# A change to a kernel

A Trainium2 kernel in raw Bass. Each change is traced through the code before it is run; then its result is given, and at the end why.

## The inputs

From the reference program:

~~~python
D_MODEL = 1024
BATCH = 1
SEQ = 256
DEPTH = 2
D_FF = 2816
RWKV_HEADS = 8
RWKV_HEAD_DIM = 64
RWKV_WIDTH = RWKV_HEADS * RWKV_HEAD_DIM
RWKV_DECAY_RANK = 32
RWKV_A_RANK = 32
RWKV_GATE_RANK = 96
MLSTM_HEADS = 4
MLSTM_HEAD_DIM = 128
MLSTM_WIDTH = MLSTM_HEADS * MLSTM_HEAD_DIM
MLSTM_CONV = 4
MLSTM_CHUNK = 128
RWKV_COLS = 3 * RWKV_WIDTH + RWKV_DECAY_RANK + RWKV_A_RANK + RWKV_GATE_RANK
MLSTM_COLS = 4 * MLSTM_WIDTH + 2 * MLSTM_HEADS
GATE_COLS = 2 * D_MODEL
N_IN = RWKV_COLS + MLSTM_COLS + GATE_COLS
RMS_EPS = 1e-6
RWKV_GN_EPS = 64e-5
MLSTM_NORM_EPS = 1e-5
L2_EPS = 1e-12
kernel_name = 'hybrid_rwkv7_mlstm_macaron_adaln'
~~~

The reference program's inputs, by name, type and shape:

~~~text
x: float32 [1, 256, 1024]
c: float32 [1, 1024]
ada_w: float32 [2, 1024, 9216]
ada_b: float32 [2, 9216]
norm_g: float32 [2, 3, 1024]
ffn_w_in: float32 [2, 2, 1024, 5632]
ffn_w_out: float32 [2, 2, 2816, 1024]
mix_w_in: float32 [2, 1024, 5800]
rwkv_mu: float32 [2, 1696]
rwkv_w0: float32 [2, 512]
rwkv_w_up: float32 [2, 32, 512]
rwkv_a0: float32 [2, 512]
rwkv_a_up: float32 [2, 32, 512]
rwkv_g_up: float32 [2, 96, 512]
rwkv_k_k: float32 [2, 512]
rwkv_k_a: float32 [2, 512]
rwkv_r_k: float32 [2, 8, 64]
rwkv_ln_g: float32 [2, 512]
rwkv_ln_b: float32 [2, 512]
mlstm_conv_w: float32 [2, 4, 1024]
mlstm_conv_b: float32 [2, 1024]
mlstm_gate_b: float32 [2, 8]
mlstm_ln_g: float32 [2, 512]
branch_w_rwkv: float32 [2, 512, 1024]
branch_w_mlstm: float32 [2, 512, 1024]
mix_w_out: float32 [2, 1024, 1024]
final_g: float32 [1024]
~~~

## The kernel

This version passes the check below. Parts that the changes do not touch are left out, as marked.

~~~python
from contextlib import ExitStack
import numpy as np
import concourse.bass as bass
from concourse import mybir
F32 = mybir.dt.float32
ALU = mybir.AluOpType
ACT = mybir.ActivationFunctionType
AXX = mybir.AxisListType.X
P = 128
D = 1024
KT = D // P
T = 256
# ... lines 13 to 15 left out
NC = FF // P
# ... lines 17 to 19 left out
SLOT = 3 * D
# ... lines 21 to 46 left out
N_PROJ = len(PROJ)
U_GATES = NC + N_PROJ
# ... lines 49 to 57 left out
    last, places, held, had = [-1] * RING_CELLS, [], [], []
# ... lines 59 to 81 left out
def pair_before(label, buffers):
    i, at = PAIR_NAMES.index(label), 2 if buffers else 1
    return next((PAIR_NAMES[n] for n in reversed(range(i)) if PAIRS[n][at] == PAIRS[i][at]), None)
# ... lines 85 to 98 stand in the diff
UNITS = 4
def ada_blocks(l, half):
    if half == 0:
# ... lines 102 to 121 left out
    before, done = 0.0, []
# ... lines 123 to 145 left out
    def step(self, label=None, layer=None):
        self.count += 1
        if label is not None:
            key = (self.layer if layer is None else layer, label)
            assert key not in self.labels, key
            self.labels[key] = self.count
        return self.sem, 1
    def close(self):
        self.numbers[self.name] = self.labels
    def at(self, l, label):
        if self.known is None:
            return self.sem, 1
        return self.sem, self.known[(l, label)]
    def last(self, l=None):
        return self.sem, self.count
def trunk(nc, numbers, x_in, c_in, ada_w, ada_b, norm_g, ffn_w_in, ffn_w_out, mix_w_in, rwkv_mu, rwkv_w0,
          rwkv_w_up, rwkv_a0, rwkv_a_up, rwkv_g_up, rwkv_k_k, rwkv_k_a, rwkv_r_k, rwkv_ln_g, rwkv_ln_b,
          conv_w, conv_b, gate_b, mlstm_ln_g, branch_r, branch_m, w_out, final_g, out):
    with ExitStack() as ctx:
# ... lines 165 to 168 left out
        def view(flat, *shape):
            names = "abcd"[:len(shape)]
            return flat.rearrange("p (" + " ".join(names) + ") -> p " + " ".join(names),
                                  **dict(zip(names, shape)))
        x = sb("x", [P, KT, T])
        xn = sb("xn", [P, TT, D])
        hT = sb("hT", [P, KT, T])
        ring = sb("ring", [P, RING_CELLS * 1024])
        ada_stage = sb("ada_stage", [P, 2, 4, BLOCK])
        ada_acc = sb("ada_acc", [P, 2, BLOCK])
        ada_turn = sb("ada_turn", [P, BLOCK])
# ... lines 180 to 220 left out
        arena = sb("arena", [P, 16128])
        taken = [0]
        t_sums = view(y_both[:, :, :].rearrange("p a b -> p (a b)"), 4, 4, P)
        def carve(*shape):
            size = int(np.prod(shape))
            flat = arena[:, taken[0]:taken[0] + size]
# ... lines 227 to 282 left out
        ada_first = view(arena[:, 2048:2048 + 6 * 4 * BLOCK], 6, 4, BLOCK)
        out_sums = view(arena[:, 6144:6144 + 3 * 2048], 3, 4, 4, P)
        merged_sums = view(arena[:, 3072:5120], 4, 4, P)
        final_diag = view(raw[:, :, :].rearrange("p a b -> p (a b)")[:, 0:D], KT, P)
# ... lines 287 to 293 stand in the diff
        y_tmp = layer_sets[0][0][2]
        branch_gates = view(ada_stage[:, :, :, :].rearrange("p a b c -> p (a b c)"), KT, 2, T)
        merged = view(xn[:, :, :].rearrange("p a b -> p (a b)"), KT, T)
        yn_r = xn[:, :, 0:512]
        yn_m = xn[:, :, 512:1024]
        ps = ctx.enter_context(nc.psum_tensor("ps", [P, 8, 512], F32))
        def quad(b):
            return view(ps[:, b, :], 4, P)
        def duo(b):
            return view(ps[:, b, :], 2, T)
        slot_full = [sem(f"slot_full{s}") for s in range(FULLS)]
        slot_free = sem("slot_free")
# ... lines 306 to 325 left out
        PE = Steps("pe_done", numbers, sem("pe_done"))
        DV = Steps("dve_done", numbers, sem("dve_done"))
        AC = Steps("act_done", numbers, sem("act_done"))
        PO = Steps("pool_done", numbers, sem("pool_done"))
        def slot(l, use, size=SLOT):
            at = 1024 * RING[l * USES + use][0]
            return ring[:, at:at + size]
# ... lines 333 to 336 left out
        def landed(l, use):
            u = l * USES + use
            return full_of(l, use), 16 * sum(FILL[n % USES] for n in range(u % FULLS, u + 1, FULLS))
        def tile_weights(l, place):
            b, at = place
            return view(slot(l, NC + b, 8 * WIDE[b]), 8, WIDE[b])[:, :, at:at + P]
        def pair_weights(l, label):
            _, _, _, top, bottom = PAIRS[PAIR_NAMES.index(label)]
            if bottom is None:
# ... lines 346 to 351 stand in the diff
            if label == "gates 1":
                return in_parts, in_parts[:, 3, :]
# ... lines 354 to 379 left out
        def _(sp):
            waited = [0]
            def room(l, use):
                u, before = l * USES + use, RING[l * USES + use][1]
                if before >= 0:
                    sp.wait_ge(slot_free, before + 1)
# ... lines 386 to 412 left out
            for l in range(DEPTH):
# ... lines 414 to 423 left out
                for ct in range(KT):
                    use = U_GATES + ct
                    room(l, use)
                    for n, col in enumerate((C_GR, C_GM)):
                        sp.dma_start(view(slot(l, use, 2048), 2, 8, P)[:, n],
                                     win[:, :, col + ct * P:col + ct * P + P]).then_inc(full_of(l, use), 16)
# ... lines 430 to 452 left out
        def _(po):
# ... lines 454 to 485 left out
            po.tensor_tensor(view(quarters_of[:, :], NH, 32), ident[:, 64:68].unsqueeze(2).broadcast_to([P, NH, 32]),
                             ident[:, 96:100].unsqueeze(2).broadcast_to([P, NH, 32]), ALU.add).then_inc(*PO.step())
# ... lines 488 to 517 left out
            for l in range(DEPTH):
                for half in range(2):
                    if half:
                        po.wait_ge(*PE.at(l, "num"))
                        po.memset(xf[32:64, :, 0:32], 0.0).then_inc(*PO.step())
                        po.memset(xf[96:128, :, 0:32], 0.0).then_inc(*PO.step(f"xf {l}"))
                    for n, (layer, col) in enumerate(ada_blocks(l, half)):
                        for h in range(UNITS):
                            v = ADA_BEFORE[l, half] * UNITS + n * UNITS + h
                            po.wait_ge(ada_done, 4 * (v + 1) if v < 2 else 16 + 2 * (v - 1))
                            if v == 0:
                                po.wait_ge(*landed(0, up_use(0, 1)))
# ... lines 530 to 534 left out
        def _(ac):
            def act(out_, in_, func, label=None, **kw):
                nc.scalar.activation(out_, in_, func, **kw).then_inc(*AC.step(label))
# ... lines 538 to 559 left out
            def ffn(l, half, before):
                nc.scalar.preload_act_table(ACT.Silu)
                for s in range(STEPS):
# ... lines 563 to 586 left out
                    nc.scalar.activation(part[:, 0, :], ps[:, bank_x, 0:256], ACT.Copy).then_inc(x_copied, 1)
# ... lines 588 to 590 left out
                    nc.scalar.activation(part[:, 1, :], ps[:, bank_x, 0:256], ACT.Copy).then_inc(x_copied, 1)
                    ac.wait_ge(z_products, 2 * i + 1)
                    nc.scalar.activation(part[:, 2, :], ps[:, bank_z, 0:256], ACT.Copy).then_inc(z_copied, 1)
                    ac.wait_ge(x_products, 3 * i + 3)
                    nc.scalar.activation(part[:, 3, :], ps[:, bank_x, 0:256], ACT.Copy).then_inc(x_copied, 1)
# ... lines 596 to 645 left out
            for l in range(DEPTH):
# ... lines 647 to 652 left out
                def raw_tiles(first, bank, label):
                    ac.wait_ge(*PE.at(l, label))
                    act(raw[:, first:first + 2, 1:T + 1], duo(bank), ACT.Copy, label)
                def conv_tiles(first, bank, label):
                    ac.wait_ge(*PE.at(l, label))
                    act(conv_in[:, first:first + 2, 3:T + 3], duo(bank), ACT.Copy, label)
                def first_of(label):
                    bank = PAIRS[PAIR_NAMES.index(label)][1]
                    ac.wait_ge(*PE.at(l, f"{label} bank"))
# ... lines 662 to 673 stand in the diff
                    for n, (dst, rows) in enumerate(((sw, RB_W0), (aa, RB_A0))):
                        for q in range(2):
                            p = 2 * g + q
                            act(dst[:, q, :], duo(6 + n)[:, q, :], ACT.Sigmoid, f"sigmoids {g}" if n and q else None,
# ... lines 678 to 743 left out
                for b in range(2):
                    ac.wait_ge(*PE.at(l, f"state {b}"))
                    act(c_aug[:, 2 * b:2 * b + 2, :], duo(4 + b)[:, :, 0:129], ACT.Copy, f"state {b}")
                ac.wait_ge(*PE.at(l, "o 1"))
                act(sig_o[:, 2:4, :], duo(1), ACT.Sigmoid, "o 1")
                first_of("gates 0")
                ac.wait_ge(*DV.at(l, "m variance"))
# ... lines 751 to 759 stand in the diff
                    act(dst[:, :, 0:64], view(ps[:, 0, :], 8, 64), ACT.Copy)
                    act(dst[64:128, :, 64:128], view(ps[0:64, 1, :], 8, 64), ACT.Copy)
                    act(dst[0:64, :, 64:128], view(ps[64:128, 1, :], 8, 64), ACT.Copy, f"turned {name}")
                def copied(label, bank):
                    ac.wait_ge(*PE.at(l, label))
                    act(px[:, 0], view(ps[:, bank, :], 16, 32), ACT.Copy, label)
                def power(label):
                    ac.wait_ge(*PE.at(l, label))
                    for g in range(2):
# ... lines 769 to 791 stand in the diff
                    act(az[:, 8 * g:8 * g + 8, 0:64], view(ps[:, g, :], 8, 64), ACT.Copy, "turned a" if g else None)
                ac.wait_ge(*PE.at(l, "xo"))
                act(xf[0:32, :, 32:64], view(ps[0:32, 2, :], 16, 32), ACT.Copy, "xo")
                for h in range(2):
# ... lines 796 to 815 stand in the diff
                        ac.wait_ge(*DV.at(l, f"out parts {p - 1}"))
                    act(out_parts[:, 7, :], ps[:, 2 * p, 0:P], ACT.Copy, f"out first {p}")
# ... lines 818 to 840 left out
        def _(dv):
            V = nc.vector
            def link(l, ins, label=None):
                ins.then_inc(*DV.step(label))
                dv.wait_ge(*DV.last(l))
            def free(ins, label=None):
                ins.then_inc(*DV.step(label))
# ... lines 848 to 962 left out
            def ffn_down(l, half):
                t_sums_of(l, half, 1)
                for p in range(PAIRS_FF - 2):
                    dv.wait_ge(*PE.at(l, f"sums read {half} {p}"))
# ... lines 967 to 996 left out
            def residual(l, half, name):
# ... lines 998 to 1016 left out
                dv.wait_ge(*PE.at(l, f"sums read {half} {PAIRS_FF - 1}"))
# ... lines 1018 to 1023 left out
            def token_sums(l, name):
                dv.wait_ge(*PO.at(None, "constants"))
                x11, x12, x21, x22 = (hT[:, k:k + 4, t:t + P] for k in (0, 4) for t in (0, P))
                t1, t2, t3, t4 = (t_sums[:, n] for n in range(4))
                for k in (0, 1, 2, 4, 6):
                    dv.wait_ge(*AC.at(l, f"hT {name} {k}"))
                dv.wait_ge(*DV.at(l, f"hT {name} 7"))
                done = t_sums_done(l, name)
                V.tensor_tensor(t1, x12, x11, ALU.subtract).then_inc(t_summed, 1)
                V.tensor_tensor(t3, x22, x12, ALU.subtract).then_inc(t_summed, 1)
                dv.wait_ge(t_summed, done - 3)
                V.tensor_tensor(t2, x22, t1, ALU.subtract).then_inc(t_summed, 1)
                dv.wait_ge(t_summed, done - 1)
                V.tensor_tensor(t4, x21, t2, ALU.subtract).then_inc(t_summed, 1)
            def weight_sums(l, half, p, late):
# ... lines 1039 to 1042 left out
                a11, a12, a21, a22 = (w[:, k:k + 4, g, :] for g in range(2) for k in (0, 4))
                s1, s2, s3, s4 = (w_sums[:, p % 2, n] for n in range(4))
                if not late:
                    dv.wait_ge(*landed(l, up_use(half, p)))
                    V.tensor_tensor(s1, a21, a22, ALU.add).then_inc(w_summed, 1)
                    V.tensor_tensor(s3, a11, a21, ALU.subtract).then_inc(w_summed, 1)
                    return
                dv.wait_ge(w_summed, done + 1)
                V.tensor_tensor(s2, s1, a11, ALU.subtract).then_inc(w_summed, 1)
                dv.wait_ge(w_summed, done + 3)
                V.tensor_tensor(s4, a12, s2, ALU.subtract).then_inc(w_summed, 1)
            def down_sums(l, half, p):
                done = 4 * SUMS_BEFORE[l, half, "down", p]
                w = down_weights(l, half, p)
                a11, a21, a12, a22 = (w[:, c, d] for c in range(2) for d in range(2))
                s1, s2, s3, s4 = (d_sums[:, p % 2, n] for n in range(4))
                dv.wait_ge(*landed(l, down_use(half, p)))
                V.tensor_tensor(s1, a21, a22, ALU.add).then_inc(w_summed, 1)
                V.tensor_tensor(s3, a11, a21, ALU.subtract).then_inc(w_summed, 1)
                dv.wait_ge(w_summed, done + 1)
                V.tensor_tensor(s2, s1, a11, ALU.subtract).then_inc(w_summed, 1)
                dv.wait_ge(w_summed, done + 3)
                V.tensor_tensor(s4, a12, s2, ALU.subtract).then_inc(w_summed, 1)
            def t_sums_of(l, half, batch):
# ... lines 1067 to 1069 left out
                if batch == 2:
                    dv.wait_ge(slot_free, l * USES + down_use(half, 2) + 1)
# ... lines 1072 to 1074 left out
                t1, t2, t3, t4 = (dst[:, :, n, :] for n in range(4))
                done = t_hid_done(l, half, first)
                V.tensor_tensor(t1, b12, b11, ALU.subtract).then_inc(h_summed, 1)
                V.tensor_tensor(t3, b22, b12, ALU.subtract).then_inc(h_summed, 1)
                dv.wait_ge(h_summed, done - 3)
                V.tensor_tensor(t2, b22, t1, ALU.subtract).then_inc(h_summed, 1)
                dv.wait_ge(h_summed, done - 1)
                V.tensor_tensor(t4, b21, t2, ALU.subtract).then_inc(h_summed, 1)
# ... lines 1083 to 1163 left out
            for l in range(DEPTH):
# ... lines 1165 to 1180 left out
                sets = layer_sets[l]
                def shift(cur, prev, mu, dst, label, scratch):
                    link(l, V.tensor_tensor(scratch, prev, cur, ALU.subtract))
# ... lines 1184 to 1190 stand in the diff
                    free(V.tensor_tensor(t1, x12, x11, ALU.subtract), "in t1")
                    free(V.tensor_tensor(t3, x22, x12, ALU.subtract))
                    dv.wait_ge(*DV.at(l, "in t1"))
                    link(l, V.tensor_tensor(t2, x22, t1, ALU.subtract))
                    free(V.tensor_tensor(t4, x21, t2, ALU.subtract), "in t sums")
                def pair(label, dst):
                    bank = PAIRS[PAIR_NAMES.index(label)][1]
                    sums, first = parts_of(label)
                    both = view(ps[:, bank:bank + 2, :].rearrange("p a b -> p (a b)"), 8, P)
# ... lines 1200 to 1210 left out
                def pair_sums(label):
# ... lines 1212 to 1214 left out
                    for use in pair_uses(label):
                        dv.wait_ge(*landed(l, use))
                    a, b = pair_weights(l, label)
                    a11, a12, a21, a22 = a[:, 0:4, :], a[:, 4:8, :], b[:, 0:4, :], b[:, 4:8, :]
                    s1, s2, s3, s4 = (in_sums[:, buffer, n] for n in range(4))
                    dv.wait_ge(*DV.last(l))
                    free(V.tensor_tensor(s1, a21, a22, ALU.add), f"s1 {label}")
                    free(V.tensor_tensor(s3, a11, a21, ALU.subtract))
# ... lines 1223 to 1228 stand in the diff
                    if label is not None:
                        dv.wait_ge(*AC.at(l, label))
                    for i in (first, first + 1):
# ... lines 1232 to 1249 left out
                def prep_first(g):
# ... lines 1251 to 1253 left out
                    if g:
                        dv.wait_ge(slot_free, HELD_BEFORE[l] + 1)
# ... lines 1256 to 1365 left out
                dv.wait_ge(*PE.at(l, "num"))
                num = ps[:, 4:8, :].rearrange("p a (b c) -> p (a b) c", b=2)
# ... lines 1368 to 1373 left out
                for c in range(2):
                    free(V.tensor_tensor(ym4[:, c], num[:, 4 * c:4 * c + 4, 0:128],
                                         stat[:, 2, 4 * c:4 * c + 4].unsqueeze(2).broadcast_to([P, 4, P]),
                                         ALU.mult), "num read" if c else None)
# ... lines 1378 to 1385 stand in the diff
                        dv.wait_ge(*AC.at(l, "o 1"))
                    free(V.scalar_tensor_tensor(y_m[:, h, :], duo(4 + h // 2)[:, h % 2, :],
# ... lines 1388 to 1397 left out
                def flat(a):
# ... lines 1399 to 1414 left out
                def masked_mk(g):
                    dv.wait_ge(*PE.at(l, f"kr {g}"))
                    for h in range(2):
                        free(V.tensor_tensor(mk[:, 8 * g + h:8 * g + 8:2, :], view(ps[:, 4 + h, :], 4, P),
                                             mask_t[:, 1:3, :].rearrange("p m n -> p (m n)").unsqueeze(1)
                                             .broadcast_to([P, 4, P]), ALU.mult), f"kr {g}" if h else None)
                dv.wait_ge(*PE.at(l, "n"))
                masked(px[:, 0], "n16", 0)
                dv.wait_ge(*DV.last(l))
                flipped("nt16", pt, px[:, 0])
# ... lines 1425 to 1451 stand in the diff
                                         mask_t[:, 0, :].unsqueeze(1).broadcast_to([P, 8, 64]), ALU.mult),
                         "mrb" if h else None)
# ... lines 1454 to 1459 stand in the diff
                free(V.tensor_tensor(by_chunk(gt_s), ps[:, 2:4, 0:256].rearrange("p c (q n) -> p c q n", q=4),
                                     by_chunk(diag), ALU.add), "gt")
                dv.wait_ge(*PE.at(l, "qt"))
                for g in range(2):
                    free(V.tensor_tensor(qt[:, 4 * g:4 * g + 4].rearrange("p e (c n) -> p c e n", c=2),
# ... lines 1465 to 1476 stand in the diff
                link(l, V.tensor_copy(y_q[:, :, :, 1], view(ps[:, 5, :], 2, 4, 64)), "y")
                y_heads = yn_r.rearrange("p a (b c) -> p a b c", b=8)
# ... lines 1479 to 1490 left out
                t1, t2, t3, t4 = (merged_sums[:, n] for n in range(4))
                def out_weight_sums(p):
                    use = U_OUT + p
                    w = view(slot(l, use, 2048), 8, 2, P)
                    a11, a12, a21, a22 = (w[:, k:k + 4, g, :] for g in range(2) for k in (0, 4))
                    s1, s2, s3, s4 = (out_sums[:, p, n] for n in range(4))
                    dv.wait_ge(*landed(l, use))
                    free(V.tensor_tensor(s1, a21, a22, ALU.add), f"out s1 {p}")
                    free(V.tensor_tensor(s3, a11, a21, ALU.subtract), f"out s3 {p}")
                    dv.wait_ge(*DV.at(l, f"out s1 {p}"))
# ... lines 1501 to 1523 left out
                for p in range(3):
                    both = view(ps[:, 2 * p:2 * p + 2, :].rearrange("p a b -> p (a b)"), 8, P)
# ... lines 1526 to 1563 left out
        def _(pe):
            def mm(out_, lhsT, rhs, start=True, stop=True, **kw):
                return nc.tensor.matmul(out_, lhsT, rhs, start=start, stop=stop, **kw)
# ... lines 1567 to 1575 left out
            def ahead(l, name, w0, w1, w2):
                pe.wait_ge(*DV.at(l, f"factors {name}"))
                for n, w in enumerate((w0, w1, w2)):
                    for k in range(KT):
# ... lines 1580 to 1588 left out
                        if n == k == 0:
                            last.then_inc(slot_free, 1)
                return last
            def hT_ready(l, name, k):
                pe.wait_ge(*(AC if k in (0, 1, 2, 4, 6) else DV).at(l, f"hT {name} {k}"))
# ... lines 1594 to 1605 left out
            def ffn(l, half, name, before):
                n0 = steps_before(l, half)
                owed = [False]
                def used(ins, k):
                    if k == 0 and owed[0]:
                        ins.then_inc(slot_free, 1)
                        owed[0] = False
                def up(s):
                    w = up_weights(l, half, 0)
                    if s == 0:
                        pe.wait_ge(*landed(l, up_use(half, 0)))
# ... lines 1617 to 1628 left out
                def up_pair(p):
                    w = up_weights(l, half, p)
                    x11, x12, x21, x22 = (lambda j, k=k, t=t: hT[:, k + j, t:t + P] for k in (0, 4) for t in (0, P))
                    a11, a12, a21, a22 = (w[:, k:k + 4, g, :] for g in range(2) for k in (0, 4))
                    t1, t2, t3, t4 = (lambda j, n=n: t_sums[:, n, j, :] for n in range(4))
                    s1, s2, s3, s4 = (w_sums[:, p % 2, n] for n in range(4))
                    summed, i = 4 * SUMS_BEFORE[l, half, "up", p], pairs_before(l, half, p)
                    bank_x, bank_w, bank_z = up_banks(p)
                    pe.wait_ge(*landed(l, up_use(half, p)))
# ... lines 1638 to 1646 left out
                    product(bank_x, a11, x11, first=True).then_inc(x_products, 1)
# ... lines 1648 to 1651 left out
                    product(bank_x, s2, t2).then_inc(x_products, 1)
                    product(bank_z, s1, t1, first=True).then_inc(z_products, 1)
                    pe.wait_ge(x_copied, 3 * i + 2)
                    product(bank_x, s3, t3).then_inc(x_products, 1)
                    pe.wait_ge(w_summed, summed + 4)
                    pe.wait_ge(z_copied, i + 1)
                    product(bank_z, s4, x22, final=True).then_inc(z_products, 1)
                    pe.wait_ge(x_copied, 3 * i + 3)
                    product(bank_x, a22, t4, final=True).then_inc(gu_ready, 1)
# ... lines 1661 to 1673 left out
                def down_product(number, p):
                    w = down_weights(l, half, p)
                    a11, a21, a12, a22 = (w[:, c, d] for c in range(2) for d in range(2))
                    b11, b12, b21, b22 = (hidT[:, 2 * p + c, t:t + P] for c in range(2) for t in (0, P))
                    s1, s2, s3, s4 = (d_sums[:, p % 2, n] for n in range(4))
                    t1, t2, t3, t4 = (t_hid[p][:, n, :] for n in range(4))
                    bank, a, b, sums = {1: (0, a11, b11, 0), 6: (1, s2, t2, 3), 7: (2, s3, t3, 2), 5: (3, s1, t1, 1),
                                        2: (4, a12, b21, 0), 3: (5, s4, b22, 4), 4: (6, a22, t4, 0)}[number]
                    if number == 1:
                        pe.wait_ge(*landed(l, down_use(half, p)))
                        pe.wait_ge(h_summed, t_hid_done(l, half, p))
                    if sums:
                        pe.wait_ge(w_summed, 4 * SUMS_BEFORE[l, half, "down", p] + sums)
# ... lines 1687 to 1690 left out
                    if sums == 4:
                        last.then_inc(*PE.step(f"sums read {half} {p}"))
                    if p == PAIRS_FF - 1 and sums != 4:
                        last.then_inc(*PE.step(f"P{number} {half}"))
                    elif number == 4:
                        last.then_inc(slot_free, 1)
# ... lines 1697 to 1770 left out
            for l in range(DEPTH):
# ... lines 1772 to 1774 left out
                owed = [False]
                def block_of(b):
                    use = NC + b
                    pe.wait_ge(*landed(l, use))
                    return view(slot(l, use, 8 * WIDE[b]), 8, WIDE[b])
                def product(out_, w, cols, tokens=None, after=False):
                    for k in range(KT):
# ... lines 1782 to 1787 left out
                        if k == 0 and owed[0]:
                            last.then_inc(slot_free, 1)
# ... lines 1790 to 1795 left out
                def pair(label, begin=True, end=True):
                    _, bank, buffer, _, _ = PAIRS[PAIR_NAMES.index(label)]
                    for use in pair_uses(label):
                        pe.wait_ge(*landed(l, use))
                    a, b = pair_weights(l, label)
                    both = view(ps[:, bank:bank + 2, :].rearrange("p a b -> p (a b)"), 8, P)
                    def halves(w, k):
                        return lambda j: w[:, k + j, :]
                    def one(place, w, x_):
                        for j in range(4):
                            last = mm(both[:, place, :], w(j), x_(j), start=(j == 0), stop=(j == 3))
                            if j == 0 and owed[0]:
                                last.then_inc(slot_free, 1)
# ... lines 1809 to 1815 stand in the diff
                            pe.wait_ge(*DV.at(l, pair_before(label, False)))
                        one(0, halves(a, 0), x11)
                        one(1, halves(a, 4), x21)
                        pe.wait_ge(*DV.at(l, "in t sums"))
                        one(3, halves(b, 4), t4)
                        pe.wait_ge(*DV.at(l, f"sums {label}"))
                        one(2, s3, t3).then_inc(*PE.step(f"{label} bank"))
                    if not end:
                        return
                    one(4, s2, t2)
# ... lines 1826 to 1845 stand in the diff
                    for q in range(2):
                        p = 2 * g + q
                        for n, rows in enumerate((slice(0, 32), slice(32, 64))):
                            last = mm(duo(6 + n)[:, q, :], up_wa[rows, p * P:p * P + P], low_wa[rows, :])
# ... lines 1850 to 1982 left out
                last.then_inc(*PE.step("num"))
# ... lines 1984 to 2181 left out
                last.then_inc(*PE.step("y"))
                pe.wait_ge(*AC.at(l, "low g"))
                for b in range(2):
# ... lines 2185 to 2191 stand in the diff
                            last = turn(duo(2 + b)[:, p % 2, t * P:t * P + P], yn_r[:, t, p * P:p * P + P])
                    last.then_inc(*PE.step(f"y turned {b}"))
                def branch(n, j, y, label):
                    use = U_BRANCH + 2 * n + j // 2
                    if j % 2 == 0:
                        pe.wait_ge(*landed(l, use))
                    w = view(slot(l, use, 2048), 4, 512)
                    for i in range(2):
                        at = (2 * j + i) % 4 * P
                        for k in range(4):
                            last = mm(duo(4 + j)[:, i, :], w[:, k, at:at + P], y[:, k, :], start=(k == 0),
                                      stop=(k == 3))
                            if i == k == 0 and owed[0]:
                                last.then_inc(slot_free, 1)
                                owed[0] = False
                    last.then_inc(*PE.step(f"{label} {j}"))
# ... lines 2208 to 2215 stand in the diff
                        y_turned(0)
                        y_turned(1)
                pe.wait_ge(*DV.at(l, "y_r"))
# ... lines 2219 to 2221 left out
                def out_pair(p):
                    w = view(slot(l, U_OUT + p, 2048), 8, 2, P)
                    both = view(ps[:, 2 * p:2 * p + 2, :].rearrange("p a b -> p (a b)"), 8, P)
                    a11, a12, a21, a22 = (w[:, k:k + 4, g, :] for g in range(2) for k in (0, 4))
                    return both, a11, a12, a22, *(out_sums[:, p, n] for n in range(4))
                def seventh(out_, a, b, label=None):
                    for k in range(4):
                        last = mm(out_, a[:, k, :], b[:, k, :], start=(k == 0), stop=(k == 3))
                        if k == 0 and owed[0]:
                            last.then_inc(slot_free, 1)
# ... lines 2232 to 2235 left out
                t1, t2, t3, t4 = (merged_sums[:, n] for n in range(4))
                pe.wait_ge(*DV.at(l, "merge 1"))
                for p in range(3):
                    both, a11, a12, a22, s1, s2, s3, s4 = out_pair(p)
                    pe.wait_ge(*landed(l, U_OUT + p))
                    seventh(both[:, 0, :], a11, m11)
                pe.wait_ge(*DV.at(l, "out t1"))
                for p in range(2):
                    both, a11, a12, a22, s1, s2, s3, s4 = out_pair(p)
                    pe.wait_ge(*DV.at(l, f"out s1 {p}"))
                    seventh(both[:, 5, :], s1, t1)
                pe.wait_ge(*DV.at(l, "merge 3"))
                for p in range(3):
                    both, a11, a12, a22, s1, s2, s3, s4 = out_pair(p)
                    seventh(both[:, 1, :], a12, m21)
                    pe.wait_ge(*DV.at(l, "out t3"))
                    pe.wait_ge(*DV.at(l, f"out s3 {p}"))
                    seventh(both[:, 2, :], s3, t3)
                    pe.wait_ge(*DV.at(l, "out t4"))
                    seventh(both[:, 3, :], a22, t4, f"out bank {p}")
                    if p == 2:
                        pe.wait_ge(*DV.at(l, "out s1 2"))
                        seventh(both[:, 5, :], s1, t1)
                    pe.wait_ge(*DV.at(l, "out t2"))
                    pe.wait_ge(*DV.at(l, f"out s2 {p}"))
                    seventh(both[:, 4, :], s2, t2)
                    pe.wait_ge(*DV.at(l, f"out s4 {p}"))
# ... lines 2263 to 2265 left out
                pe.wait_ge(*landed(l, U_OUT + 3))
                for i in range(2):
                    for k in range(KT):
                        last = mm(duo(6)[:, i, :], w[:, k, i * P:i * P + P], merged[:, k, :], start=(k == 0),
                                  stop=(k == KT - 1))
                        if k == 0 and owed[0]:
                            last.then_inc(slot_free, 1)
# ... lines 2273 to 2311 left out
~~~

## The check

Each version is built for the chip and then run in the instruction-level simulator with its race detector on. The run must end, and the outputs must be finite and agree with the reference within bounds. A version can fail by a data race, a semaphore race, a deadlock, NaN or inf, wrong values, a read of memory that it has not written, or a refusal by the build. The simulator fills memory that was never written with NaN and refuses most reads of bytes that still belong to an earlier tile. The race detector takes semaphore waits and drains, with what follows from them, as order. Queue order serves between TensorE's matmuls and transposes, except in the row-tile case below; on another engine it does not order a compute instruction's write after an earlier compute instruction's read, whatever the distance. It also counts as data races, when nothing orders them, two engines on one PSUM bank and 32-partition quadrant, reads included; two matmuls from different row tiles of one tiling mode into one bank and quadrant; and two Pool instructions in which different Q7 cores both read or both write the same 16 partitions, the cores being counted from each operand's start partition. A wait on an engine's compute instruction covers its earlier compute instructions. Most reads of SBUF or PSUM bytes last written under another tensor's name are refused, padding included.

## Change 1, to the kernel above

~~~diff
--- before.py
+++ after.py
@@ -85,14 +85,13 @@
 def pair_uses(label):
     _, _, _, top, bottom = PAIRS[PAIR_NAMES.index(label)]
     return [U_GATES + top] if bottom is None else [NC + b for b in sorted({top[0], bottom[0]})]
-GATE_PLACES = (("num", 5), ("n", 8), ("a", 8), ("b", 8), ("c", 8), ("d", 8), ("e", 8), ("f", 9), ("h", 7),
-               ("i", 4), ("j", 5), ("k", 5), ("tail", 13))
-GATE_BANK = (2, 3, 6, 7, 6, 7, 6, 7)
-def gate_steps(place):
-    first = 32
-    for name, n in GATE_PLACES:
+SEVENTHS = (("num", 4), ("n", 3), ("a", 4), ("b", 3), ("c", 4), ("d", 3), ("e", 4), ("f", 3), ("h", 4), ("i", 3),
+            ("j", 4), ("k", 3))
+def gate_sevenths(place):
+    first = 0
+    for name, n in SEVENTHS:
         if name == place:
-            return range(first, first + n)
+            return [(2 + s // 7, s % 7) for s in range(first, first + n)]
         first += n
 BLOCK = 512
 WIDE_BLOCK = 1024
@@ -287,7 +286,7 @@
         scaled = view(arena[:, 0:KT * (T + 1)], KT, T + 1)
         quarters = view(xn[:, :, :].rearrange("p a b -> p (a b)"), 2, 4, 2, P)
         in_sums = view(ada_stage[:, :, :, :].rearrange("p a b c -> p (a b c)"), 2, 4, 4, P)
-        in_t_sums = view(arena[:, 3072:5120], 4, 4, P)
+        in_t_sums = [view(flat, 4, P) for flat in (ada_acc[:, 0, :], ada_acc[:, 1, :], ada_turn[:, :], arena[:, 15616:16128])]
         in_parts = view(xn[:, 1, 0:5 * P], 5, P)
         gate_parts = view(xn[:, 0, 0:4 * P], 4, P)
         shift_tmp = view(xn[:, 0, 0:512], 2, T)
@@ -346,6 +345,10 @@
                 w = view(slot(l, U_GATES + top, 2048), 2, 8, P)
                 return w[:, 0], w[:, 1]
             return tile_weights(l, top), tile_weights(l, bottom)
+        def gate_blocks(l, ct):
+            flat = slot(l, U_GATES + ct)
+            w, more = view(flat[:, 0:2048], 2, 2, 4, P), view(flat[:, 2048:3072], 2, 4, P)
+            return w[:, 0, 0], w[:, 0, 1], w[:, 1, 0], w[:, 1, 1], more[:, 0], more[:, 1]
         def parts_of(label):
             if label == "gates 0":
                 return gate_parts, gate_parts[:, 3, :]
@@ -662,12 +665,12 @@
                     if pair_before(label, False) is not None:
                         ac.wait_ge(*DV.at(l, pair_before(label, False)))
                     act(parts_of(label)[1], ps[:, bank, 0:P], ACT.Copy, f"{label} first")
-                def gates(place):
-                    for s in gate_steps(place):
-                        if s % 16 == 15:
-                            ct = s // 16
-                            ac.wait_ge(*PE.at(l, f"gates {ct}"))
-                            act(branch_gates[:, ct], duo(GATE_BANK[ct]), ACT.Sigmoid, f"gates {ct}")
+                def gate_first(ct):
+                    ac.wait_ge(*PE.at(l, f"gates {ct} bank"))
+                    act(gate_parts[:, 3, :], ps[:, 6, 0:P], ACT.Copy, f"gates {ct} first")
+                def gate_sigmoid(ct):
+                    ac.wait_ge(*DV.at(l, f"gates {ct}"))
+                    act(branch_gates[:, ct], branch_gates[:, ct], ACT.Sigmoid, f"gates {ct}")
                 def sigmoids(g):
                     ac.wait_ge(*PE.at(l, f"up w {g}"))
                     ac.wait_ge(*PE.at(l, f"up {g}"))
@@ -751,9 +754,8 @@
                 act(stat[:, 1, 0:8], stat[:, 1, 0:8], ACT.Sqrt, "m deviation", scale=1.0 / P, bias=eps[:, 2:3])
                 first_of("gates 1")
                 for ct in range(2):
-                    ac.wait_ge(*DV.at(l, f"gates {ct}"))
-                    act(branch_gates[:, ct], branch_gates[:, ct], ACT.Sigmoid, f"gates {ct}")
-                gates("num")
+                    gate_sigmoid(ct)
+                gate_first(2)
                 def turned(name):
                     ac.wait_ge(*PE.at(l, f"turned {name}"))
                     dst = {"v": v_tm, "b": b_tm, "k": k_tm}[name].rearrange("p q t c -> p (q t) c")
@@ -769,23 +771,22 @@
                         if g:
                             ac.wait_ge(*DV.at(l, f"{label} 1"))
                         act(px[:, 0, 8 * g:8 * g + 8], view(ps[:, 2 + g, :], 8, 64)[:, :, 0:32], ACT.Copy, f"{label} {g}")
-                gates("n")
                 ac.wait_ge(*DV.at(l, "x 1"))
                 copied("p2", 2)
                 ac.wait_ge(*DV.at(l, "o32"))
                 act(o64.rearrange("p (e h) n -> p h e n", h=2),
                     ps[:, 0:2, :].rearrange("p h (e n) -> p h e n", n=64)[:, :, :, 0:32], ACT.Copy, "o64")
-                gates("a")
+                gate_sigmoid(2)
+                gate_first(3)
                 power("px 4")
                 turned("v")
-                gates("b")
                 power("px 8")
-                gates("c")
-                gates("d")
+                gate_sigmoid(3)
+                gate_first(4)
                 copied("g32", 3)
-                gates("e")
+                gate_sigmoid(4)
+                gate_first(5)
                 turned("b")
-                gates("f")
                 copied("g64", 3)
                 for g in range(2):
                     ac.wait_ge(*PE.at(l, "turned a"))
@@ -796,20 +797,20 @@
                     ac.wait_ge(*PE.at(l, "z0"))
                     act(az[:, h::2, 64:128], view(ps[:, 4 + h, :], 8, 64), ACT.Copy, "z0" if h else None)
                 turned("k")
-                gates("h")
+                gate_sigmoid(5)
+                gate_first(6)
                 for n, bank in ((0, 3), (1, 2)):
                     ac.wait_ge(*PE.at(l, f"uz {n}"))
                     act(uz[:, 8 * n:8 * n + 8:2, :], quad(bank), ACT.Copy, f"uz {n}")
-                gates("i")
                 ac.wait_ge(*PE.at(l, "h"))
                 h_c = h_s.rearrange("p (q c) n -> p c q n", q=4)
                 act(h_c[:, 0::2], view(ps[:, 0, :], 2, 4, 64), ACT.Copy)
                 act(h_c[:, 1], view(ps[:, 1, 0:256], 4, 64), ACT.Copy, "h")
-                gates("j")
-                gates("k")
+                gate_sigmoid(6)
+                gate_first(7)
+                gate_sigmoid(7)
                 ac.wait_ge(*DV.at(l, "r variance"))
                 act(stat[:, 1, 0:16], stat[:, 1, 0:16], ACT.Sqrt, "r deviation", scale=1.0 / 64, bias=eps[:, 1:2])
-                gates("tail")
                 for p in range(3):
                     ac.wait_ge(*PE.at(l, f"out bank {p}"))
                     if p:
@@ -1184,7 +1185,7 @@
                     link(l, V.scalar_tensor_tensor(dst, scratch, mu, cur, ALU.mult, ALU.add), label)
                 def in_token_sums():
                     x11, x12, x21, x22 = (hT[:, k:k + 4, t:t + P] for k in (0, 4) for t in (0, P))
-                    t1, t2, t3, t4 = (in_t_sums[:, n] for n in range(4))
+                    t1, t2, t3, t4 = in_t_sums
                     for k in (0, 1, 2, 4, 6):
                         dv.wait_ge(*AC.at(l, f"hT half 0 {k}"))
                     dv.wait_ge(*DV.at(l, "hT half 0 7"))
@@ -1223,6 +1224,35 @@
                     dv.wait_ge(*DV.at(l, f"s1 {label}"))
                     link(l, V.tensor_tensor(s2, s1, a11, ALU.subtract))
                     free(V.tensor_tensor(s4, a12, s2, ALU.subtract), f"sums {label}")
+                def gate_sums_first(ct):
+                    a11, a12, a21, a22, s1, s2 = gate_blocks(l, ct)
+                    dv.wait_ge(*landed(l, U_GATES + ct))
+                    free(V.tensor_tensor(s1, a21, a22, ALU.add), f"s1 gates {ct}")
+                    dv.wait_ge(*DV.at(l, f"s1 gates {ct}"))
+                    free(V.tensor_tensor(a21, a11, a21, ALU.subtract), f"s3 gates {ct}")
+                def gate_sums_second(ct):
+                    a11, a12, a21, a22, s1, s2 = gate_blocks(l, ct)
+                    dv.wait_ge(*DV.at(l, f"s1 gates {ct}"))
+                    free(V.tensor_tensor(s2, s1, a11, ALU.subtract), f"s2 gates {ct}")
+                def gate_sums_last(ct):
+                    a11, a12, a21, a22, s1, s2 = gate_blocks(l, ct)
+                    dv.wait_ge(*DV.at(l, f"s2 gates {ct}"))
+                    dv.wait_ge(*PE.at(l, f"gates {ct} a12"))
+                    free(V.tensor_tensor(a12, a12, s2, ALU.subtract), f"s4 gates {ct}")
+                def gate_pair(ct):
+                    both = view(ps[:, 6:8, :].rearrange("p a b -> p (a b)"), 8, P)
+                    sums, first = gate_parts, gate_parts[:, 3, :]
+                    a, b = branch_gates[:, ct, 0, :], branch_gates[:, ct, 1, :]
+                    dv.wait_ge(*PE.at(l, f"gates {ct}"))
+                    dv.wait_ge(*AC.at(l, f"gates {ct} first"))
+                    dv.wait_ge(*DV.last(l))
+                    link(l, V.tensor_tensor(sums[:, 0, :], first, both[:, 4, :], ALU.add))
+                    free(V.tensor_tensor(a[:, 0:P], first, both[:, 1, :], ALU.add))
+                    link(l, V.tensor_tensor(sums[:, 1:3, :], sums[:, 0:1, :].broadcast_to([P, 2, P]),
+                                            both[:, 2:6:3, :], ALU.add))
+                    free(V.tensor_tensor(b[:, 0:P], sums[:, 1, :], both[:, 3, :], ALU.add), f"gates {ct} bank read")
+                    free(V.tensor_tensor(b[:, P:T], sums[:, 1, :], both[:, 5, :], ALU.add))
+                    free(V.tensor_tensor(a[:, P:T], sums[:, 2, :], both[:, 6, :], ALU.add), f"gates {ct}")
                 def conv_pair(label, first):
                     pair(label, lambda i: conv_in[:, first + i, 3:T + 3])
                 def shifted(first, label=None):
@@ -1378,8 +1408,12 @@
                 dv.wait_ge(*DV.last(l))
                 head_sums(l, ym4, 8, P, view(qk_flat[:, 0:1024], 2, 4, P), "m")
                 head_scaled(l, ym4, 8, P, "m")
+                gate_sums_first(2)
+                gate_sums_second(2)
                 for ct in range(2):
                     pair(f"gates {ct}", lambda i, ct=ct: branch_gates[:, ct, i, :])
+                gate_sums_last(2)
+                gate_sums_first(3)
                 for h in range(NH):
                     dv.wait_ge(*PE.at(l, f"y_m {h // 2}"))
                     if h == 0:
@@ -1425,27 +1459,43 @@
                 free(V.tensor_tensor(px[:, 1], px[:, 0], spread[:, :].unsqueeze(1).broadcast_to([P, 16, 32]), ALU.add),
                      "x 1")
                 masked(o32, "o32", 1)
+                gate_pair(2)
                 dv.wait_ge(*AC.at(l, "p2"))
                 flipped("p2t", pt, px[:, 0])
+                gate_sums_second(3)
+                gate_sums_last(3)
+                gate_sums_first(4)
                 power("px 4")
+                gate_sums_second(4)
+                gate_pair(3)
                 power("px 8")
+                gate_sums_last(4)
+                gate_sums_first(5)
                 grow("x 8", px[:, 1])
                 dv.wait_ge(*DV.last(l))
                 flipped("x16", xt, px[:, 1])
+                gate_sums_second(5)
+                gate_pair(4)
                 masked_mk(0)
+                gate_sums_last(5)
+                gate_sums_first(6)
                 grow("x 32", xt)
                 dv.wait_ge(*DV.last(l))
                 flipped("x64", pt, xt)
+                gate_sums_second(6)
+                gate_pair(5)
+                masked_mk(1)
                 for r in range(4):
                     rows, at = slice(32 * r, 32 * r + 32), 32 * (r % 2)
                     free(V.tensor_copy(xf[rows, :, at:at + 32], xt[rows, :, :]))
-                masked_mk(1)
                 dv.wait_ge(*PE.at(l, "xo"))
                 free(V.tensor_copy(xf[64:96, :, 32:64], view(ps[64:96, 2, :], 16, 32)), "xf")
                 free(V.tensor_tensor(view(diag.rearrange("p a b -> p (a b)"), 4, 2, 64),
                                      ident2[:, :].unsqueeze(1).unsqueeze(1).broadcast_to([P, 4, 2, 64]),
                                      view(pend[:, :, :].rearrange("p g c -> p (g c)"), 4, 4)[:, :, 1:3].unsqueeze(3)
                                      .broadcast_to([P, 4, 2, 64]), ALU.mult))
+                gate_sums_last(6)
+                gate_sums_first(7)
                 dv.wait_ge(*PE.at(l, "mrb"))
                 for h in range(2):
                     free(V.tensor_tensor(mrb[:, h::2, :], view(ps[:, 4 + h, :], 8, 64),
@@ -1454,6 +1504,8 @@
                 for n, bank in ((0, 1), (1, 0)):
                     dv.wait_ge(*PE.at(l, f"uz {n}"))
                     free(V.tensor_copy(uz[:, 8 * n + 1:8 * n + 8:2, :], quad(bank)), f"uz {n}")
+                gate_sums_second(7)
+                gate_pair(6)
                 def by_chunk(a):
                     return a.rearrange("p (q c) n -> p c q n", q=4)
                 dv.wait_ge(*PE.at(l, "gt"))
@@ -1465,12 +1517,15 @@
                                          ps[:, 4:6, 256 * g:256 * g + 256].rearrange("p c (e n) -> p c e n", n=64),
                                          sets[g][0][:, :, :, 1, :].rearrange("p q t (c n) -> p c (q t) n", c=2),
                                          ALU.add), "qt" if g else None)
+                gate_sums_last(7)
                 dv.wait_ge(*AC.at(l, "h"))
                 h3, s2 = h_s.rearrange("p (q c) n -> p q c n", q=4), s_s.rearrange("p (q c) n -> p q c n", q=4)
                 for c in (1, 2):
                     dv.wait_ge(*PE.at(l, f"chain {c}"))
                     free(V.tensor_tensor(s2[:, :, c - 1, :], view(ps[:, 2, 256 * (c - 1):256 * c], 4, 64),
                                          h3[:, :, c, :], ALU.add), f"chain {c}")
+                gate_pair(7)
+                dv.wait_ge(*DV.last(l))
                 dv.wait_ge(*PE.at(l, "y"))
                 y_q = yn_r.rearrange("p t (q h n) -> p t q h n", q=4, h=2)
                 free(V.tensor_copy(y_q[:, :, :, 0], view(ps[:, 4, :], 2, 4, 64)))
@@ -1809,7 +1864,7 @@
                                 owed[0] = False
                         return last
                     x11, x12, x21, x22 = (lambda j, k=k, t=t: hT[:, k + j, t:t + P] for k in (0, 4) for t in (0, P))
-                    t1, t2, t3, t4 = (lambda j, n=n: in_t_sums[:, n, j, :] for n in range(4))
+                    t1, t2, t3, t4 = (lambda j, t=t: t[:, j, :] for t in in_t_sums)
                     s1, s2, s3, s4 = (lambda j, n=n: in_sums[:, buffer, n, j, :] for n in range(4))
                     if begin:
                         if pair_before(label, False) is not None:
@@ -1826,20 +1881,35 @@
                     one(5, s1, t1)
                     one(6, s4, x22).then_inc(*PE.step(label))
                 def gates(place):
-                    for s in gate_steps(place):
-                        ct, half, k = s // 16, s // 8 % 2, s % 8
-                        use = U_GATES + ct
-                        if s % 16 == 0:
-                            pe.wait_ge(*landed(l, use))
-                            pe.wait_ge(*(AC.at(l, f"gates {ct - 2}") if ct >= 4 else
-                                         DV.at(l, "num read")))
-                        w = view(slot(l, use, 2048), 2, 8, P)[:, half]
-                        last = mm(duo(GATE_BANK[ct])[:, half, :], w[:, k, :], hT[:, k, :], start=(k == 0),
-                                  stop=(k == KT - 1))
-                        if owed[0]:
-                            last.then_inc(slot_free, 1)
-                            owed[0] = False
-                        if s % 16 == 15:
+                    x11, x12, x21, x22 = (lambda j, k=k, t=t: hT[:, k + j, t:t + P] for k in (0, 4) for t in (0, P))
+                    t1, t2, t3, t4 = (lambda j, t=t: t[:, j, :] for t in in_t_sums)
+                    both = view(ps[:, 6:8, :].rearrange("p a b -> p (a b)"), 8, P)
+                    for ct, n in gate_sevenths(place):
+                        a11, s4, s3, a22, s1, s2 = gate_blocks(l, ct)
+                        a12 = s4
+                        if n == 0:
+                            pe.wait_ge(*landed(l, U_GATES + ct))
+                            pe.wait_ge(*DV.at(l, f"gates {ct - 1} bank read" if ct > 2 else "num read"))
+                        elif n == 3:
+                            pe.wait_ge(*DV.at(l, f"s3 gates {ct}"))
+                        elif n == 4:
+                            pe.wait_ge(*DV.at(l, f"s2 gates {ct}"))
+                            if ct > 2:
+                                pe.wait_ge(*DV.at(l, f"gates {ct - 1}"))
+                        elif n == 6:
+                            pe.wait_ge(*DV.at(l, f"s4 gates {ct}"))
+                        at, w, x_ = ((0, a11, x11), (1, a12, x21), (3, a22, t4), (2, s3, t3), (4, s2, t2), (5, s1, t1),
+                                     (6, s4, x22))[n]
+                        for j in range(4):
+                            last = mm(both[:, at, :], w[:, j, :], x_(j), start=(j == 0), stop=(j == 3))
+                            if j == 0 and owed[0]:
+                                last.then_inc(slot_free, 1)
+                                owed[0] = False
+                        if n == 1:
+                            last.then_inc(*PE.step(f"gates {ct} a12"))
+                        elif n == 3:
+                            last.then_inc(*PE.step(f"gates {ct} bank"))
+                        elif n == 6:
                             last.then_inc(*PE.step(f"gates {ct}"))
                             owed[0] = True
                 def r_up(g):
@@ -2185,7 +2255,6 @@
                     for p in (2 * b, 2 * b + 1):
                         last = mm(duo(b)[:, p % 2, :], up_g[:, p * P:p * P + P], low_g[:, :])
                     last.then_inc(*PE.step(f"g {b}"))
-                gates("tail")
                 def y_turned(b):
                     for p in (2 * b, 2 * b + 1):
                         for t in range(TT):
@@ -2208,8 +2277,8 @@
                     owed[0] = j % 2 == 1
                 pe.wait_ge(*DV.at(l, "y"))
                 for j in range(4):
-                    if j >= 2:
-                        pe.wait_ge(*AC.at(l, f"gates {4 + j}"))
+                    if j == 2:
+                        pe.wait_ge(*DV.at(l, "gates 7"))
                     branch(0, j, y_m, "branch m")
                     if j == 1:
                         pe.wait_ge(*DV.at(l, "r normed"))
~~~

### Trace

1. Hunks in diff order.
- `SEVENTHS`/`gate_sevenths` replace the k-step schedule with product indices from ct 2.
- `in_t_sums` moves from `arena[3072:5120]` to `ada_acc[0]`, `ada_acc[1]`, `ada_turn`, `arena[15616:16128]`.
- `gate_blocks` views a whole `SLOT` of 3072 floats.
- Scalar: `gates(...)` becomes `gate_first` (bank 6) and `gate_sigmoid` (in place in `branch_gates`).
- Vector: `gate_sums_first/second/last` and `gate_pair` are added and interleaved; `masked_mk(1)` moves before the `xf` copies; `dv.wait_ge(*DV.last(l))` is added before `y`.
- Tensor: `gates` writes eight places of banks 6 and 7; `gates("tail")` goes; `branch` waits on DV `gates 7` at j = 2.

2. The schedule. The counts are 4+3 six times, 42 in all. Trip s=0 gives (2,0), s=3 gives (2,3), s=21 (start of `d` minus 4) gives (5,0) only if three pairs precede it. The pairs are num/n for ct 2, a/b for 3, c/d for 4, so s=21 is the first of `e`, ct 5. The last, s=41, gives (7,6). Every ct is complete.

3. Weight layout. The load writes `view(slot, 2, 8, P)[:, n]`; `gate_blocks` reads the same 2048 floats as `2, 2, 4, P`. This yields a11, a12 from half 0 and a21, a22 from half 1, as `pair_sums` splits a and b. The tensor side names them `a11, s4, s3, a22, s1, s2`, with `a12 = s4`. The seven (place, w, x) entries match `pair`: 0, 1, 3, 2, 4, 5, 6.

4. Are the in-place sums safe? s3 overwrites a21 after `dv.wait_ge(*DV.at(l, f"s1 gates {ct}"))`, which covers the read of a21; no product uses the original a21. s2 waits on s1. s4 overwrites a12 after waiting on s2 and on PE `gates {ct} a12`, stepped at n == 1. Tensor waits: n=3 on s3, n=4 on s2 (which covers s1), n=6 on s4. All reads and writes are ordered.

5. The sums' arithmetic. sums0 = place 0 + place 4; a[0:P] = place 0 + place 1; sums1 and sums2 = sums0 + places 2 and 5 (`2:6:3`); b[0:P] = sums1 + place 3; b[P:T] = sums1 + place 5; a[P:T] = sums2 + place 6. With s2t2, s3t3, s1t1, a22t4 and s4x22 in those places this is the Winograd recombination. Each Vector operation has one PSUM operand, which the Trainium skill's PSUM page requires (a second would read as zeros). The `link` calls order the reads of the sums.

6. PSUM banks, first trip ct=2. n=0 waits `num read`, after which `num` in banks 4 to 7 has been read. Places 0 to 3 fill bank 6, then `gates 2 bank`; Scalar reads bank 6 while PE fills places 4 to 6 in bank 7. Vector waits for both PE `gates 2` and AC `gates 2 first`. Middle trip ct=4: n=0 waits `gates 3 bank read`, placed after the reads of places 1, 2 and 3, and through Vector's wait Scalar's read is covered. n=4 waits DV `gates 3` before bank 7. Last trip: `branch` j=2 and 3 take banks 6 and 7 after DV `gates 7`. The Trainium skill's PSUM rule counts bank and quadrant, reads included; each pair here is ordered.

7. `gate_parts[:, 3]`: `gate_first(2)` follows sigmoids 0 and 1, each waiting on DV. `gate_first(3)` follows `gate_sigmoid(2)`, which waits DV `gates 2`, past Vector's reads. The same holds through ct=7. `gate_parts` shares `xn[:, 0, 0:512]` with `yn_r`; the new `dv.wait_ge(*DV.last(l))` precedes the `y` copies and covers `gate_pair(7)`.

8. Does the merge lose its order after the sigmoids, since PE no longer waits on AC `gates 6/7`? Scalar's `gate_sigmoid(7)` now precedes `r deviation`. A Vector wait on that deviation covers every earlier Scalar compute instruction. The merge's own lines are left out; its reading comes after the normed y, so the new position keeps the cover.

9. Life of the token sums. PE needs them until ct=7, n=5. Vector's next use of `ada_acc` follows a staging load into `ada_stage`, which still holds `branch_gates` until the merge; the merge follows the PE products. At the start, `in_token_sums` waits for `hT half 0`, after the first half's work. The `arena[15616:16128]` floats lie above `ada_first`, which ends at 14336, and above `out_sums`, ending at 12288. The arena ends at exactly 16128. The carves are left out, so their top is not shown.

10. Could the engines wait in a circle? `gate_sums_last(2)` waits on n=1 of place `num`, which needs only `num read`. `gate_pair(3)` needs PE `b`, AC `gates 3 first` (before Scalar's `px 4`) and s4 of ct 3 (before Vector's `px 4`). `gate_sums_last(5)` waits n=1 of `e`, whose n=0 needs `gates 4 bank read`, already given by `gate_pair(4)`. `gate_pair(6)` needs Scalar's `gate_first(6)`, placed before its `uz` copies, and place `i`. `gate_sums_last(7)` precedes Vector's `chain 1`; it needs n=1 of `j`, whose own waits are met by `gate_pair(6)`. The PE call sites are left out; nothing printed closes a cycle.

11. Slot lifetime. `owed[0]` is set at n=6, and the first mm of the next `gates` place, or of `branch` after ct 7, increments `slot_free`. By then PE has waited on s4, Vector's last access of the slot, so a refill is ordered behind it. The loads need landed slots one ct ahead while the present one is held; ring room is left out.

12. Slot size. `slot(l, U_GATES + ct)` takes 3072 floats, though the load fills 2048. Does the third cell belong to this use? `SLOT = 3 * D` is the default size, but the ring's places are left out. s1 and s2 are written there before they are read, so no unwritten read arises. If the gates held two cells, the next use's load would race; no printed line says so.

13. `masked_mk(1)` before the `xf` copies needs only PE `kr 1`, and Vector's data are disjoint. `gate_sigmoid` in place waits DV `gates {ct}`. Both close.

14. Weighing. The formulas, banks, in-place writes and handshakes hold on every printed trip. The riskiest new accesses are s1/s2 in the slot's third cell and the token sums at the arena's end, whose reservations are unprinted; the riskiest printed one, s4 over a12, is closed by the wait on PE `gates {ct} a12`. The forecast is a pass, with a data race as the main alternative.

Verdict before the run: it passes the check (chance of passing: 70 in 100).

### Result

The version passed the check. It also gave the right result on a Trainium2 chip.

## Why change 1 passed

A near version failed with a data race:

~~~text
PsumBankConflict: PSUM bank conflict (core 0): DVE READ(ps) and the earlier PE WRITE(ps) both use PSUM bank 7, partitions 0-31, and nothing orders them: the earlier instruction is PE instruction #1466 and engine DVE is only synchronized with PE instructions through #1462.
Prior Instruction I-7192 :  PE Matmult out=[dt.float32@ps_set+3840:[[4096, 128], [1, 128]]] in=[dt.float32@hT_set+1920:[[2048, 128], [1, 128]], dt.float32@ring_set+3968:[[12288, 128], [1, 128]]] start_tensor_calc=False stop_tensor_calc=True tile_size=(128, 128) tile_position=(0, 0)  update:S[pe_done]++1
[cut]
~~~

From that version to this one:

~~~diff
--- before.py
+++ after.py
@@ -1244,5 +1244,5 @@
                     sums, first = gate_parts, gate_parts[:, 3, :]
                     a, b = branch_gates[:, ct, 0, :], branch_gates[:, ct, 1, :]
-                    dv.wait_ge(*PE.at(l, f"gates {ct} s1"))
+                    dv.wait_ge(*PE.at(l, f"gates {ct}"))
                     dv.wait_ge(*AC.at(l, f"gates {ct} first"))
                     dv.wait_ge(*DV.last(l))
@@ -1253,5 +1253,4 @@
                     free(V.tensor_tensor(b[:, 0:P], sums[:, 1, :], both[:, 3, :], ALU.add), f"gates {ct} bank read")
                     free(V.tensor_tensor(b[:, P:T], sums[:, 1, :], both[:, 5, :], ALU.add))
-                    dv.wait_ge(*PE.at(l, f"gates {ct}"))
                     free(V.tensor_tensor(a[:, P:T], sums[:, 2, :], both[:, 6, :], ALU.add), f"gates {ct}")
                 def conv_pair(label, first):
@@ -1911,6 +1910,4 @@
                         elif n == 3:
                             last.then_inc(*PE.step(f"gates {ct} bank"))
-                        elif n == 5:
-                            last.then_inc(*PE.step(f"gates {ct} s1"))
                         elif n == 6:
                             last.then_inc(*PE.step(f"gates {ct}"))
~~~

The place most easily broken is `gate_pair`. It reads places 4, 5 and 6 of `both`, all in PSUM bank 7, and TensorE writes them one after another. `dv.wait_ge(*PE.at(l, f"gates {ct}"))` stands before the first `both[:, 4, :]` read, and that step is put on the last matmul of n == 6. Vector therefore enters the bank only when place 6 is finished.

The near version waited first on `gates {ct} s1`, stepped at n == 5, and on `gates {ct}` only before reading `both[:, 6, :]`. By data alone that suffices for places 4 and 5. The message shows a PE write at `ps_set+3840`. Bank 7 starts at 3584, so this is place 6, and `stop_tensor_calc=True` marks its fourth matmul, #1466. Vector was ordered only through #1462, the end of place 5 four matmuls earlier. The Vector read is not named; likely it is that of place 4, the first in bank 7. The rule is in the check and the message: two engines on one bank and quadrant must be ordered, even on other columns. The Trainium skill's PSUM page says such overlap raises `PSUM_COLLISION` and spoils reads. The near version on a chip: not run.

The other end is kept by n == 4, which waits on DV `gates {ct - 1}` before bank 7 is written again.

The trace in hindsight. The forecast was right. Step 6 decided it: it has Vector wait for PE `gates 2` and applies the bank rule with reads included. Step 14 named s4 over a12 as the riskiest printed access; the near run shows the bank 7 wait to be a real danger too.

Step 1, "writes eight places", is false: the view `both` has eight places, but the seven products write only places 0 to 6. Step 2, "start of `d` minus 4", is false: `d` starts at 18, and 21 is the start of `e`. Step 10, "needs only `num read`", is false: n == 0 also waits on `landed(l, U_GATES + ct)`.

Steps 8, 9, 10, 11 and 12 rested partly on left-out lines: the merge, Pool's work and the carves, the PE call sites, and ring room. The pass settles these for the check: no race in the third cell or the moved token sums, and no deadlock.

To carry over. When a change lets Vector read some products of a PSUM bank, check that its wait covers every TensorE write into that bank and quadrant, not just those into the columns it reads, or that the later TensorE write waits for Vector's read.
